# A change to a kernel

A Trainium2 kernel in Tile for eight cores. Each change is traced through the code before it is run; then its result is given, and at the end why.

## The inputs

From the reference program:

~~~python
D_MODEL = 1024
BATCH = 1
SEQ = 2048
DEPTH = 1
N_MIXERS = 2
HEAD_DIM = 64
MIX_WIDTH = 3 * D_MODEL // 4
MEM_WIDTH = D_MODEL - MIX_WIDTH
MEM_HEADS = 4
MEM_HEAD_DIM = MEM_WIDTH // MEM_HEADS
MEM_TOKENS = 256
RWKV_HEADS = MIX_WIDTH // HEAD_DIM
DECAY_LORA = 64
ICLR_LORA = 64
GATE_LORA = 128
RWKV_COLS = 3 * MIX_WIDTH + DECAY_LORA + ICLR_LORA + GATE_LORA
RWKV_IN = RWKV_COLS + MEM_WIDTH
DIFF_HEADS = MIX_WIDTH // (2 * HEAD_DIM)
DIFF_IN = 3 * MIX_WIDTH + MEM_WIDTH
D_FF = 4 * D_MODEL
N_RWKV_LAYERS = (DEPTH + N_MIXERS - 1) // N_MIXERS
N_DIFF_LAYERS = DEPTH // N_MIXERS
Q_BLOCK = 128
RMS_EPS = 1e-6
GN_EPS = 64e-5
kernel_name = "rwkv7_diffattn_alibi_memxattn_hybrid"
~~~

The reference program's inputs, by name, type and shape, before any split over the cores:

~~~text
x: bfloat16 [1, 2048, 1024]
mem: bfloat16 [1, 256, 1024]
norm_mix_g: bfloat16 [1, 1024]
norm_ffn_g: bfloat16 [1, 1024]
w_out: bfloat16 [1, 1024, 1024]
w_ff1: bfloat16 [1, 1024, 4096]
w_ff2: bfloat16 [1, 4096, 1024]
mem_norm_g: bfloat16 [1024]
w_mem_kv: bfloat16 [1024, 512]
mem_q_norm_g: bfloat16 [1, 64]
mem_k_norm_g: bfloat16 [1, 64]
rw_in: bfloat16 [1, 1024, 2816]
rw_mu: bfloat16 [1, 2560]
rw_w0: bfloat16 [1, 768]
rw_w2: bfloat16 [1, 64, 768]
rw_a0: bfloat16 [1, 768]
rw_a2: bfloat16 [1, 64, 768]
rw_g2: bfloat16 [1, 128, 768]
rw_k_k: bfloat16 [1, 768]
rw_k_a: bfloat16 [1, 768]
rw_r_k: bfloat16 [1, 12, 64]
rw_lnx_g: bfloat16 [1, 768]
rw_lnx_b: bfloat16 [1, 768]
df_in: bfloat16 [0, 1024, 2560]
df_q_norm_g: bfloat16 [0, 2, 64]
df_k_norm_g: bfloat16 [0, 2, 64]
df_lq1: bfloat16 [0, 64]
df_lk1: bfloat16 [0, 64]
df_lq2: bfloat16 [0, 64]
df_lk2: bfloat16 [0, 64]
df_subln_g: bfloat16 [0, 128]
~~~

## The kernel

This version passes the check below.

~~~python
import numpy as np
import ml_dtypes
import concourse.bass as bass
from concourse import mybir
BF = mybir.dt.bfloat16
F32 = mybir.dt.float32
A = mybir.AluOpType
AF = mybir.ActivationFunctionType
AX = mybir.AxisListType
P = 128
CW = float(np.exp(-0.5))
GROUPS = [list(range(8))]
def input_shard_spec():
    return {}
def _const_table():
    p = np.arange(128)
    q = p % 64
    c64 = np.arange(64)
    cols = []
    pos = {}
    def add(name, arr):
        pos[name] = (sum(a.shape[1] for a in cols), arr.shape[1])
        cols.append(arr.astype(np.float32))
    add("ident", np.eye(128))
    add("bones", (p[:, None] // 64) == (p[None, :] // 64))
    add("cmat", np.eye(128) - ((p[:, None] // 64) == (p[None, :] // 64)) / 64.0)
    i2 = q[:, None] == c64[None, :]
    add("i2", i2)
    st = q[:, None] < c64[None, :]
    inc = q[:, None] <= c64[None, :]
    low = q[:, None] > c64[None, :]
    add("mbt", np.concatenate([-1.0 * st, -1.0 * inc], axis=1))
    add("mkt", np.concatenate([1.0 * st, 1.0 * inc], axis=1))
    add("mab", -1.0 * low)
    def lev(m):
        return ((q[:, None] // m) % 2 == 1) & ((c64[None, :] // m) == (q[:, None] // m) - 1)
    l1 = lev(1)
    l1t = ((c64[None, :] // 1) % 2 == 1) & ((q[:, None]) == c64[None, :] - 1)
    add("m1", np.concatenate([l1, l1t], axis=1))
    add("mlev", np.concatenate([lev(m) for m in (2, 4, 8, 16, 32)], axis=1))
    rs = np.ones((128, 64))
    rs[:, 0] = 0.0
    add("reset", rs)
    add("ones", np.ones((128, 128)))
    return np.concatenate(cols, axis=1).astype(ml_dtypes.bfloat16), pos
def kernel(tc, ins, outs):
    nc = tc.nc
    out = outs[0]
    TOK = 256
    NCH = 4
    NG = 3
    HS = (slice(0, 64), slice(64, 128))
    tab, pos = _const_table()
    tab_d = nc.inline_tensor(tab, name="ctab")
    flag_np = np.ones((8, 128), np.float32)
    flag_np[0, :] = 0.0
    flag_d = nc.inline_tensor(flag_np, name="cflag")
    cst_p = tc.sbuf_pool(name="cst", bufs=1)
    wts_p = tc.sbuf_pool(name="wts", bufs=8)
    ps_p = tc.psum_pool(name="ps", bufs=1)
    cst, wts, psp = cst_p.__enter__(), wts_p.__enter__(), ps_p.__enter__()
    grp_p = tc.sbuf_pool(name="grp", bufs=2)
    grp = grp_p.__enter__()
    PB = {"z": 2, "m": 2, "c0": 1, "c1": 1, "c2": 1, "c3": 1}
    def ps(shape, dt=F32, name="ps", tag="m"):
        return psp.tile(shape, dt, tag=tag, name=name, bufs=PB[tag])
    SHARE = {}
    for names, tag, n in (
        ("sw lnk", "f2", 2), ("kp rbm", "kp", 2),
        ("xsq memt memT wlo ev", "t4", 5),
        ("hb junk pr pT lnm wpr lny Xall xh", "t2", 5),
        ("kr y", "kr", 2), ("sq ysq sqm", "sq", 2), ("rn rry", "rn", 2), ("kka g", "kka", 2),
    ):
        for nm in names.split():
            SHARE[nm] = (tag, n)
    def G(name, shape, dt=BF, bufs=2):
        tag, bufs = SHARE.get(name, (name, bufs))
        return grp.tile(list(shape), dt, tag=tag, name=name, bufs=bufs)
    def nosync(a, b):
        tc.add_manual_dep(a.ins, b.ins.name, mybir.DependencyInfo(mybir.DependencyClass.NoSync, mybir.DependencyReason.DATA), reason="table")
    pre = {}
    def act(stage, *args, **kw):
        i = nc.scalar.activation(*args, **kw)
        if stage is not None:
            nosync(i, pre[stage])
        return i
    pid_sp = nc.sync.partition_id()
    x_in = ins["x"][0]
    pre["ln0"] = nc.scalar.preload_act_table_set("natural_log_exp_and_others")
    xt = [cst.tile([P, 1024], BF, name="x%d" % a) for a in range(2)]
    xh = G("xh", (2, 1024))
    nc.gpsimd.memset(xh[:], 0.0)
    ct = cst.tile([P, tab.shape[1]], BF, name="ct")
    nc.scalar.dma_start(out=ct[:], in_=tab_d[:, :])
    for a in range(2):
        nc.sync.dma_start(out=xt[a][:], in_=x_in[bass.ds(pid_sp * TOK + a * 128, 128), :])
    xblk = x_in.rearrange("(b p) d -> b p d", p=128)
    nc.sync.dma_start(out=xh[0:1, :], in_=xblk[bass.ds((pid_sp * 2 + 15) % 16, 1), 127, :])
    def C(name):
        o, n = pos[name]
        return ct[:, o:o + n]
    ident = C("ident")
    i2 = C("i2")
    vpos = {}
    vt = [cst.tile([P, 128], BF, name="vt%d" % i) for i in range(2)]
    nrow = [0, 0]
    for i in range(2):
        nc.gpsimd.memset(vt[i][:], 0.0)
    def vload(i, name, ap, n, eng):
        vpos[name] = (i, nrow[i])
        eng.dma_start(out=vt[i][nrow[i]:nrow[i] + n, :], in_=ap)
        nrow[i] += n
    r128 = lambda ap: ap.rearrange("(j p) -> j p", p=128)
    vload(0, "gmix", r128(ins["norm_mix_g"][0]), 8, nc.scalar)
    vload(0, "mu", r128(ins["rw_mu"][0]), 20, nc.scalar)
    vload(0, "w0", r128(ins["rw_w0"][0]), 6, nc.scalar)
    vload(0, "a0", r128(ins["rw_a0"][0]), 6, nc.scalar)
    fl = cst.tile([P, 1], F32, name="fl")
    nc.sync.dma_start(out=fl[:], in_=flag_d[bass.ds(pid_sp, 1), :].rearrange("a p -> p a"))
    vload(1, "kk", r128(ins["rw_k_k"][0]), 6, nc.gpsimd)
    vload(1, "ka", r128(ins["rw_k_a"][0]), 6, nc.gpsimd)
    vload(1, "rk", ins["rw_r_k"][0].rearrange("(j two) d -> j (two d)", two=2), 6, nc.gpsimd)
    vload(1, "lg", r128(ins["rw_lnx_g"][0]), 6, nc.gpsimd)
    vload(1, "lb", r128(ins["rw_lnx_b"][0]), 6, nc.gpsimd)
    vload(1, "gffn", r128(ins["norm_ffn_g"][0]), 8, nc.gpsimd)
    vload(1, "gmem", r128(ins["mem_norm_g"]), 8, nc.gpsimd)
    for m, src in (("mq", "mem_q_norm_g"), ("mk", "mem_k_norm_g")):
        vpos[m] = (1, nrow[1])
        for hh in range(2):
            nc.gpsimd.dma_start(out=vt[1][nrow[1]:nrow[1] + 1, hh * 64:hh * 64 + 64], in_=ins[src][0:1, :])
        nrow[1] += 1
    rw = ins["rw_in"][0].rearrange("(k p) c -> p k c", p=128)
    rwt = {}
    def load_rw(g):
        t = wts.tile([P, 8, 256], BF, tag="w4k", name="rw%d" % g)
        nc.sync.dma_start(out=t[:], in_=rw[:, :, g * 256:g * 256 + 256])
        rwt[g] = t
    load_rw(9)
    w2t = cst.tile([P, 768], BF, name="w2a2")
    nc.sync.dma_start(out=w2t[0:64, :], in_=ins["rw_w2"][0])
    nc.sync.dma_start(out=w2t[64:128, :], in_=ins["rw_a2"][0])
    g2t = cst.tile([P, 768], BF, name="g2")
    for g in range(NG):
        for g0 in (3, 0, 6):
            load_rw(g0 + g)
        if g == 0:
            nc.sync.dma_start(out=g2t[:], in_=ins["rw_g2"][0])
    load_rw(10)
    memt = G("memt", (P, 2, 1024), bufs=1)
    nc.sync.dma_start(out=memt[:], in_=ins["mem"][0].rearrange("(a p) d -> p a d", p=128))
    wkv = ins["w_mem_kv"].rearrange("(k p) c -> p k c", p=128)
    wkvt = []
    for g in range(2):
        t = wts.tile([P, 8, 256], BF, tag="w4k", name="wkv%d" % g)
        nc.sync.dma_start(out=t[:], in_=wkv[:, :, g * 256:g * 256 + 256])
        wkvt.append(t)
    wov = ins["w_out"][0].rearrange("(g b p) c -> g p b c", b=2, p=128)
    wot = [None] * 4
    for g in (3, 0, 1, 2):
        t = wts.tile([P, 2, 1024], BF, tag="w4k", name="wo%d" % g)
        nc.sync.dma_start(out=t[:], in_=wov[g])
        wot[g] = t
    f1v = ins["w_ff1"][0].rearrange("(k p) c -> p k c", p=128)
    ff1t = []
    for g in range(16):
        t = wts.tile([P, 8, 256], BF, tag="w4k", name="ffa%d" % g)
        nc.sync.dma_start(out=t[:], in_=f1v[:, :, g * 256:g * 256 + 256])
        ff1t.append(t)
    vec = [None, None]
    def load_vec(i):
        pv = ps([P, nrow[i]], BF, name="pv", tag="z")
        nc.tensor.transpose(pv[:], vt[i][0:nrow[i], :], ident[0:nrow[i], 0:nrow[i]])
        v = cst.tile([P, nrow[i]], F32, name="vec%d" % i)
        nc.vector.tensor_copy(v[:], pv[:])
        vec[i] = v
    def Vr(name, n):
        i, c = vpos[name]
        return vec[i][:, c:c + n]
    def V(name, j):
        i, c = vpos[name]
        return vec[i][:, c + j:c + j + 1]
    eps = cst.tile([P, 3], F32, name="eps")
    nc.gpsimd.memset(eps[:, 0:1], 1e-6)
    nc.gpsimd.memset(eps[:, 1:2], 64e-5)
    nc.gpsimd.memset(eps[:, 2:3], float(15.0 * np.log(2.0)))
    rz = cst.tile([P, 512], BF, name="rz")
    nc.gpsimd.tensor_copy(rz[:].rearrange("p (a b) -> p a b", a=8), C("reset")[:, None, :].to_broadcast([P, 8, 64]))
    def transpose_raw(dst, src, eng):
        rows = src.shape[0]
        pt = ps([P, 8, rows], BF, name="ptr", tag="z")
        for k in range(8):
            nc.tensor.transpose(pt[:, k, :], src[:, k * 128:k * 128 + 128], ident[0:rows, 0:rows])
        if eng is nc.scalar:
            nc.scalar.copy(dst, pt[:])
        else:
            nc.vector.tensor_copy(dst, pt[:])
    def rstd_bcast(rb, src, n, stage):
        sq = G("xsq", (P, 8, n), bufs=1)
        nc.vector.tensor_tensor(sq[:], src, src, A.mult)
        pm = ps([P, n], name="pms", tag="z")
        for k in range(8):
            nc.tensor.matmul(pm[:], lhsT=C("ones"), rhs=sq[:, k, :], start=(k == 0), stop=(k == 7))
        act(stage, rb, pm[:], AF.Ln, bias=eps[:, 0:1], scale=1.0 / 1024)
        return act(stage, rb, rb, AF.Exp, scale=-0.5)
    xT = cst.tile([P, 8, 258], BF, name="xT")
    hT = cst.tile([P, 8, 258], BF, name="hT")
    rb = cst.tile([P, 258], F32, name="rb")
    transpose_raw(xT[:, :, 2:130], xt[0][:], nc.scalar)
    transpose_raw(xT[:, :, 130:258], xt[1][:], nc.vector)
    xhT = cst.tile([P, 8, 2], BF, name="xhT")
    transpose_raw(xhT[:], xh[:], nc.vector)
    nc.gpsimd.tensor_copy(xT[:, :, 1:2], xhT[:, :, 0:1])
    last_exp = rstd_bcast(rb[:, 1:258], xT[:, :, 1:258], 257, "ln0")
    load_vec(0)
    omu = cst.tile([P, 20], F32, name="omu")
    nc.vector.tensor_scalar(omu[:], Vr("mu", 20), -1.0, 1.0, A.mult, A.add)
    nc.vector.tensor_tensor(rb[:, 1:2], rb[:, 1:2], fl[:], A.mult)
    for k in range(8):
        nc.vector.scalar_tensor_tensor(hT[:, k, 1:258], xT[:, k, 1:258], V("gmix", k), rb[:, 1:258], A.mult, A.mult)
    def proj(ctile, dst):
        pz = ps([P, 257], name="pz", tag="z")
        w = rwt[ctile // 2]
        o = (ctile % 2) * 128
        for k in range(8):
            nc.tensor.matmul(pz[:], lhsT=w[:, k, o:o + 128], rhs=hT[:, k, 1:258], start=(k == 0), stop=(k == 7))
        tmp = G("sh", (P, TOK), bufs=3)
        act(None, tmp[:], pz[:, 0:TOK], AF.Copy, scale=V("mu", ctile))
        nc.vector.scalar_tensor_tensor(dst, pz[:, 1:257], omu[:, ctile:ctile + 1], tmp[:], A.mult, A.add)
    lo = cst.tile([P, 2, TOK], BF, name="lora")
    for i in range(2):
        proj(18 + i, lo[:, i, :])
    pre["sig"] = nc.scalar.preload_act_table_set("sigmoid_and_others")
    nosync(pre["sig"], last_exp)
    sigs = []
    sigs.append(act("sig", lo[0:64, 0, :], lo[0:64, 0, :], AF.Tanh))
    css, as_ = [], []
    for g in range(NG):
        pw = ps([P, 2, TOK], name="pw", tag="z")
        pw2 = ps([P, 2, TOK], name="pw2", tag="z")
        for i in range(2):
            j = 2 * g + i
            nc.tensor.matmul(pw[:, i, :], lhsT=w2t[0:64, j * 128:j * 128 + 128], rhs=lo[0:64, 0, :], start=True, stop=True)
        for i in range(2):
            j = 2 * g + i
            nc.tensor.matmul(pw2[:, i, :], lhsT=w2t[64:128, j * 128:j * 128 + 128], rhs=lo[64:128, 0, :], start=True, stop=True)
        sw = G("sw", (P, 2, TOK), F32)
        a_ = G("a", (P, 2, TOK), bufs=3)
        for i in range(2):
            sigs.append(act("sig", sw[:, i, :], pw[:, i, :], AF.Sigmoid, bias=V("w0", 2 * g + i)))
        for i in range(2):
            sigs.append(act("sig", a_[:, i, :], pw2[:, i, :], AF.Sigmoid, bias=V("a0", 2 * g + i)))
        cs = G("cs", (P, 2, TOK), F32, bufs=3)
        nc.vector.tensor_tensor_scan(cs[:].rearrange("p a b -> p (a b)"), rz[:], sw[:].rearrange("p a b -> p (a b)"), 0.0, A.mult, A.add)
        css.append(cs)
        as_.append(a_)
    sigs.append(act("sig", lo[:, 1, :], lo[:, 1, :], AF.Sigmoid))
    pre["ln1"] = nc.scalar.preload_act_table_set("natural_log_exp_and_others")
    for i in sigs:
        nosync(pre["ln1"], i)
    load_vec(1)
    oka = cst.tile([P, 6], F32, name="oka")
    nc.vector.tensor_scalar(oka[:], Vr("ka", 6), -1.0, 1.0, A.mult, A.add)
    rkb = cst.tile([P, 6, 128], BF, name="rkb")
    for j in range(6):
        nc.gpsimd.tensor_scalar(rkb[:, j, :], C("bones"), V("rk", j), None, A.mult)
    f8 = lambda t: t[:].rearrange("p j (c t) -> p (j c) t", c=NCH)
    f1 = lambda t: t[:].rearrange("p a b -> p (a b)")
    SH = (P, 2, TOK)
    SU = (P, 8, 64)
    D = [dict() for _ in range(NG)]
    def prep(g):
        d = D[g]
        k_, r_, v_ = G("k", SH), G("r", SH), G("v", SH)
        for i in range(2):
            proj(6 + 2 * g + i, k_[:, i, :])
        for i in range(2):
            proj(2 * g + i, r_[:, i, :])
        for i in range(2):
            proj(12 + 2 * g + i, v_[:, i, :])
        cs, a_ = css[g], as_[g]
        Ew = G("Ew", (P, 8, 66))
        nc.gpsimd.memset(Ew[:, :, 0:2], 1.0)
        act("ln1", Ew[:, :, 2:66], f8(cs), AF.Exp, scale=-CW)
        Ei = G("Ei", SU)
        act("ln1", Ei[:], f8(cs), AF.Exp, scale=CW)
        kr = G("kr", SH)
        for i in range(2):
            nc.vector.tensor_scalar(kr[:, i, :], k_[:, i, :], V("kk", 2 * g + i), None, A.mult)
        sq = G("sq", SH)
        nc.vector.tensor_tensor(sq[:], kr[:], kr[:], A.mult)
        pss = ps([P, 512], name="pss", tag="z")
        nc.tensor.matmul(pss[:], lhsT=C("bones"), rhs=f1(sq), start=True, stop=True)
        lnk = G("lnk", (P, 512), F32)
        nc.vector.tensor_scalar(lnk[:], pss[:], 1e-24, float(2.0 ** 30), A.max, A.mult)
        act("ln1", lnk[:], lnk[:], AF.Ln)
        rn = G("rn", SH)
        act("ln1", f1(rn), lnk[:], AF.Exp, scale=-0.5, bias=eps[:, 2:3])
        kk = G("kkn", SH)
        nc.vector.tensor_tensor(kk[:], kr[:], rn[:], A.mult)
        AR = G("AR", (P, 8, 2, 64))
        nc.vector.tensor_tensor(AR[:, :, 0, :], f8(kk), Ew[:, :, 1:65], A.mult)
        kka = G("kka", SH)
        nc.vector.tensor_tensor(kka[:], kk[:], a_[:], A.mult)
        Bt = G("Bt", SU)
        nc.vector.tensor_tensor(Bt[:], f8(kka), Ei[:], A.mult)
        nc.vector.tensor_tensor(AR[:, :, 1, :], f8(r_), Ew[:, :, 2:66], A.mult)
        for i in range(2):
            j = 2 * g + i
            nc.vector.tensor_scalar(a_[:, i, :], a_[:, i, :], V("ka", j), oka[:, j:j + 1], A.mult, A.add)
        kp = G("kp", SH)
        nc.vector.tensor_tensor(kp[:], k_[:], a_[:], A.mult)
        Kt = G("Kt", SU)
        nc.vector.tensor_tensor(Kt[:], f8(kp), Ei[:], A.mult)
        wc = G("wc", (P, 2, 8), F32)
        nc.gpsimd.tensor_copy(wc[:, 0, :], Ew[:, :, 65])
        nc.gpsimd.tensor_scalar(wc[:, 1, :], Ew[:, :, 65], -1.0, None, A.mult)
        bc = lambda i: wc[:, i, :][:, :, None].to_broadcast([P, 8, 64])
        Bh, Kh, dW = G("Bh", SU), G("Kh", SU), G("dW", SU)
        nc.gpsimd.tensor_tensor(Bh[:], Bt[:], bc(1), A.mult)
        nc.gpsimd.tensor_tensor(Kh[:], Kt[:], bc(0), A.mult)
        nc.gpsimd.tensor_tensor(dW[:], i2[:, None, :].to_broadcast([P, 8, 64]), bc(0), A.mult)
        rk = G("rkp", SH)
        nc.gpsimd.tensor_tensor(rk[:], r_[:], kp[:], A.mult)
        d.update(AR=AR, Bt=Bt, Kt=Kt, Bh=Bh, Kh=Kh, dW=dW, rk=rk, v=v_)
    ml = C("mlev").rearrange("p (a b) -> p a b", a=5)
    def scan(g):
        d = D[g]
        AR, Bt, Kt, Bh, Kh, dW, v_ = (d[n] for n in ("AR", "Bt", "Kt", "Bh", "Kh", "dW", "v"))
        vu = f8(v_)
        X3s, RKs, TMs, UU = [], [], [], []
        for jj in range(2):
            us = [4 * jj + c for c in range(4)]
            X3, RK, TM = G("X3%d" % ((2 * g + jj) % 4), (P, 4, 3, 64), bufs=1), G("RK%d" % ((2 * g + jj) % 4), (P, 4, 2, 64), bufs=1), G("TM%d" % ((2 * g + jj) % 4), (P, 4, 5, 64), bufs=1)
            p1 = ps([P, 4, 128], name="p1", tag="c%d" % ((2 * g + jj) % 4))
            for i, u in enumerate(us):
                for h in HS:
                    nc.tensor.matmul(p1[h, i, :], lhsT=Bt[h, u, :], rhs=AR[h, u, :, :], start=True, stop=True)
            nc.vector.tensor_tensor(X3[:, :, 1:3, :].rearrange("p a b c -> p a (b c)"), p1[:], C("mbt")[:, None, :].to_broadcast([P, 4, 128]), A.mult)
            p3 = ps([P, 4, 64], name="p3", tag="c%d" % ((2 * g + jj) % 4))
            for i, u in enumerate(us):
                for h in HS:
                    nc.tensor.matmul(p3[h, i, :], lhsT=AR[h, u, 0, :], rhs=Bt[h, u, :], start=True, stop=True)
            nc.vector.tensor_tensor(X3[:, :, 0, :], p3[:], C("mab")[:, None, :].to_broadcast([P, 4, 64]), A.mult)
            p2 = ps([P, 4, 128], name="p2", tag="c%d" % ((2 * g + jj) % 4))
            for i, u in enumerate(us):
                for h in HS:
                    nc.tensor.matmul(p2[h, i, :], lhsT=Kt[h, u, :], rhs=AR[h, u, :, :], start=True, stop=True)
            nc.vector.tensor_tensor(RK[:].rearrange("p a b c -> p a (b c)"), p2[:], C("mkt")[:, None, :].to_broadcast([P, 4, 128]), A.mult)
            pt = ps([P, 4, 4, 64], BF, name="pt", tag="c%d" % ((2 * g + jj) % 4))
            for i, u in enumerate(us):
                for m, src in enumerate((AR[:, u, 0, :], Bh[:, u, :], Kh[:, u, :], vu[:, u, :])):
                    for h in HS:
                        nc.tensor.transpose(pt[h, i, m, :], src[h, :], i2[h, :])
            nc.scalar.copy(TM[:, :, 1:5, :], pt[:])
            p4 = ps([P, 4, 64], name="p4", tag="c%d" % ((2 * g + jj) % 4))
            for i in range(4):
                for h in HS:
                    nc.tensor.matmul(p4[h, i, :], lhsT=RK[h, i, 0, :], rhs=TM[h, i, 4, :], start=True, stop=True)
            nc.scalar.copy(TM[:, :, 0, :], p4[:])
            X3s.append(X3); RKs.append(RK); TMs.append(TM)
        DD = []
        for jj in range(2):
            dd = G("dd%d" % ((2 * g + jj) % 4), (P, 4, 2, 64), bufs=2)
            m1 = C("m1").rearrange("p (a b) -> p a b", a=2)[:, None].to_broadcast([P, 4, 2, 64])
            nc.vector.tensor_tensor(dd[:], X3s[jj][:, :, 0:2, :], m1, A.mult)
            nc.vector.tensor_tensor(dd[:].rearrange("p a b c -> p (a b) c"), dd[:].rearrange("p a b c -> p (a b) c"), i2[:, None, :].to_broadcast([P, 8, 64]), A.add)
            DD.append(dd)
        for l in range(5):
            for jj in range(2):
                a5 = G("am%d" % ((2 * g + jj) % 4), (P, 4, 64), bufs=1)
                nc.gpsimd.tensor_tensor(a5[:], X3s[jj][:, :, 0, :], ml[:, l][:, None, :].to_broadcast([P, 4, 64]), A.mult)
                pf = ps([P, 4, 64], name="pf", tag="c%d" % ((2 * g + jj) % 4))
                for i in range(4):
                    for h in HS:
                        nc.tensor.matmul(pf[h, i, :], lhsT=a5[h, i, :], rhs=DD[jj][h, i, 1, :], start=True, stop=True)
                F = G("F%d" % ((2 * g + jj) % 4), (P, 4, 64), bufs=1)
                nc.vector.tensor_tensor(F[:], pf[:], i2[:, None, :].to_broadcast([P, 4, 64]), A.add)
                pd = ps([P, 4, 2, 64], name="pd", tag="c%d" % ((2 * g + jj) % 4))
                dd = G("dd%d" % ((2 * g + jj) % 4), (P, 4, 2, 64), bufs=2)
                for i in range(4):
                    for h in HS:
                        if l < 4:
                            nc.tensor.matmul(pd[h, i, 0, :], lhsT=F[h, i, :], rhs=DD[jj][h, i, 0, :], start=True, stop=True)
                        nc.tensor.matmul(pd[h, i, 1, :], lhsT=DD[jj][h, i, 0, :], rhs=F[h, i, :], start=True, stop=True)
                if l < 4:
                    nc.scalar.copy(dd[:], pd[:])
                else:
                    nc.scalar.copy(dd[:, :, 1, :], pd[:, :, 1, :])
                DD[jj] = dd
        Rg, PT = G("Rg", SU, bufs=3), G("PT", SU)
        for jj in range(2):
            pu = ps([P, 4, 128], name="pu", tag="c%d" % ((2 * g + jj) % 4))
            for i in range(4):
                for h in HS:
                    nc.tensor.matmul(pu[h, i, :], lhsT=DD[jj][h, i, 1, :], rhs=TMs[jj][h, i, 0:2, :], start=True, stop=True)
            U = G("U%d" % ((2 * g + jj) % 4), (P, 4, 2, 64), bufs=1)
            nc.scalar.copy(U[:].rearrange("p a b c -> p a (b c)"), pu[:])
            UU.append(U)
            prp = ps([P, 2, 4, 64], name="prp", tag="c%d" % ((2 * g + jj) % 4))
            for i in range(4):
                u = 4 * jj + i
                for h in HS:
                    nc.tensor.matmul(prp[h, 1, i, :], lhsT=U[h, i, 1, :], rhs=TMs[jj][h, i, 2, :], start=True, stop=True)
                    nc.tensor.matmul(prp[h, 0, i, :], lhsT=U[h, i, 1, :], rhs=X3s[jj][h, i, 2, :], start=True, stop=True)
            nc.vector.tensor_tensor(PT[:, 4 * jj:4 * jj + 4, :], prp[:, 1], dW[:, 4 * jj:4 * jj + 4, :], A.add)
            nc.vector.tensor_tensor(Rg[:, 4 * jj:4 * jj + 4, :], prp[:, 0], AR[:, 4 * jj:4 * jj + 4, 1, :], A.add)
        E = G("E", (P, 3, 2, 2, 64))
        mine = G("mine", (P, 2, 2, 64))
        for c in range(4):
            pe = ps([P, 2, 128], name="pe", tag="c%d" % (2 * g % 4))
            for jj in range(2):
                u = 4 * jj + c
                TM, U = TMs[jj], UU[jj]
                for h in HS:
                    if c == 0:
                        nc.tensor.matmul(pe[h, jj, :], lhsT=TM[h, c, 2, :], rhs=U[h, c, :, :], start=True, stop=False)
                        nc.tensor.matmul(pe[h, jj, 0:64], lhsT=TM[h, c, 3, :], rhs=TM[h, c, 4, :], start=False, stop=False)
                        nc.tensor.matmul(pe[h, jj, 64:128], lhsT=dW[h, u, :], rhs=i2[h, :], start=False, stop=True)
                        continue
                    nc.tensor.matmul(pe[h, jj, 0:64], lhsT=TM[h, c, 2, :], rhs=U[h, c, 0, :], start=True, stop=False)
                    nc.tensor.matmul(pe[h, jj, 0:64], lhsT=TM[h, c, 3, :], rhs=TM[h, c, 4, :], start=False, stop=False)
                    nc.tensor.matmul(pe[h, jj, 0:64], lhsT=PT[h, u, :], rhs=E[h, c - 1, jj, 0, :], start=False, stop=True)
                    if c < 3:
                        nc.tensor.matmul(pe[h, jj, 64:128], lhsT=PT[h, u, :], rhs=E[h, c - 1, jj, 1, :], start=True, stop=True)
                    else:
                        nc.tensor.matmul(pe[h, jj, 64:128], lhsT=E[h, c - 1, jj, 1, :], rhs=PT[h, u, :], start=True, stop=True)
            dst = (E[:, c] if c < 3 else mine[:]).rearrange("p a b c -> p a (b c)")
            if c % 2:
                nc.vector.tensor_copy(dst, pe[:])
            else:
                nc.scalar.copy(dst, pe[:])
        ev = G("ev", (P, 8, 256), bufs=3)
        with tc.collective(replica_groups=GROUPS, shared_outs=[ev[:]], sems=1) as cc:
            (recv,) = cc.sems
            cc.remote_dma_broadcast_einops(ev[:], mine[:].rearrange("p a b c -> p (a b c)"), remote_sem=recv, repeat="R p f -> S p R f")
            cc.wait_inc(recv, 16, acquire=[ev[:]])
        d.update(ev=ev, E=E, Rg=Rg, X3s=X3s, RKs=RKs, TMs=TMs, UU=UU)
    def local_out(g):
        d = D[g]
        E, Rg = d["E"], d["Rg"]
        Gm = G("Gm", (P, 2, 3, 64), bufs=3)
        pg = ps([P, 2, 3, 64], name="pg")
        for jj in range(2):
            for c in range(1, 4):
                for h in HS:
                    nc.tensor.matmul(pg[h, jj, c - 1, :], lhsT=E[h, c - 1, jj, 1, :], rhs=Rg[h, 4 * jj + c, :], start=True, stop=True)
        nc.scalar.copy(Gm[:], pg[:])
        Yl = G("Yl", SU, bufs=3)
        for jj in range(2):
            py = ps([P, 4, 64], name="py")
            for c in range(4):
                u = 4 * jj + c
                for h in HS:
                    nc.tensor.matmul(py[h, c, :], lhsT=d["UU"][jj][h, c, 0, :], rhs=d["X3s"][jj][h, c, 2, :], start=True, stop=False)
                    if c:
                        nc.tensor.matmul(py[h, c, :], lhsT=E[h, c - 1, jj, 0, :], rhs=Rg[h, u, :], start=False, stop=False)
                    nc.tensor.matmul(py[h, c, :], lhsT=d["TMs"][jj][h, c, 4, :], rhs=d["RKs"][jj][h, c, 1, :], start=False, stop=True)
            nc.scalar.copy(Yl[:, 4 * jj:4 * jj + 4, :], py[:])
        g_, gl, bvg = G("g", SH), G("gl", SH, bufs=3), G("bvg", SH, bufs=3)
        pgt = ps([P, 2, TOK], name="pgt")
        for i in range(2):
            j = 2 * g + i
            nc.tensor.matmul(pgt[:, i, :], lhsT=g2t[:, j * 128:j * 128 + 128], rhs=lo[:, 1, :], start=True, stop=True)
        nc.scalar.copy(g_[:], pgt[:])
        for i in range(2):
            nc.gpsimd.tensor_scalar(gl[:, i, :], g_[:, i, :], V("lg", 2 * g + i), None, A.mult)
        pb = ps([P, 2, TOK], name="pb")
        for i in range(2):
            nc.tensor.matmul(pb[:, i, :], lhsT=rkb[:, 2 * g + i, :], rhs=d["rk"][:, i, :], start=True, stop=True)
        nc.vector.tensor_tensor(bvg[:], pb[:], d["v"][:], A.mult)
        for i in range(2):
            nc.vector.scalar_tensor_tensor(bvg[:, i, :], bvg[:, i, :], V("lb", 2 * g + i), g_[:, i, :], A.add, A.mult)
        d.update(Gm=Gm, Yl=Yl, gl=gl, bvg=bvg)
    mix = cst.tile([P, 8, TOK], BF, name="mix")
    pid_v = nc.vector.partition_id()
    def chain(g):
        d = D[g]
        ev = d["ev"]
        Xall = G("Xall", (P, 8, 128))
        nc.gpsimd.memset(Xall[:, 0, :], 0.0)
        for t in range(7):
            e = ev[:, t, :].rearrange("p (j b k) -> p j b k", j=2, b=2)
            dst = Xall[:, t + 1, :].rearrange("p (j k) -> p j k", j=2)
            if t == 0:
                nc.vector.tensor_copy(dst, e[:, :, 0, :])
                continue
            px = ps([P, 2, 64], name="px")
            for jj in range(2):
                for h in HS:
                    nc.tensor.matmul(px[h, jj, :], lhsT=e[h, jj, 1, :], rhs=Xall[h, t, jj * 64:jj * 64 + 64], start=True, stop=True)
            nc.vector.tensor_tensor(dst, px[:], e[:, :, 0, :], A.add)
        xin = G("xin", (P, 128))
        nc.vector.tensor_copy(xin[:], Xall[:, bass.ds(pid_v, 1), :].rearrange("p a b -> p (a b)"))
        py = ps([P, 2, 4, 64], name="pyx")
        for jj in range(2):
            for h in HS:
                nc.tensor.matmul(py[h, jj, 0, :], lhsT=xin[h, jj * 64:jj * 64 + 64], rhs=d["Rg"][h, 4 * jj, :], start=True, stop=True)
                nc.tensor.matmul(py[h, jj, 1:4, :], lhsT=xin[h, jj * 64:jj * 64 + 64], rhs=d["Gm"][h, jj, :, :], start=True, stop=True)
        y = G("y", (P, 512))
        nc.vector.tensor_tensor(y[:], py[:].rearrange("p a b c -> p (a b c)"), f1(d["Yl"]), A.add)
        pc = ps([P, 512], name="pc")
        nc.tensor.matmul(pc[:], lhsT=C("cmat"), rhs=y[:], start=True, stop=True)
        sq = G("ysq", (P, 512))
        nc.scalar.activation(sq[:], pc[:], AF.Square)
        pvr = ps([P, 512], name="pvr")
        nc.tensor.matmul(pvr[:], lhsT=C("bones"), rhs=sq[:], start=True, stop=True)
        ln = G("lny", (P, 512), F32)
        act("ln1", ln[:], pvr[:], AF.Ln, bias=eps[:, 1:2], scale=1.0 / 64)
        rr = G("rry", (P, 512))
        act("ln1", rr[:], ln[:], AF.Exp, scale=-0.5)
        nc.vector.tensor_tensor(rr[:], rr[:], f1(d["gl"]), A.mult)
        nc.vector.tensor_tensor(y[:], pc[:], rr[:], A.mult)
        nc.vector.tensor_tensor(mix[:, 2 * g:2 * g + 2, :].rearrange("p a b -> p (a b)"), y[:], f1(d["bvg"]), A.add)
    def split_weights(w, gname, name):
        lo_ = G("wlo", (P, 8, 256), bufs=1)
        for k4 in range(4):
            pr = G("wpr", (P, 2, 256), F32)
            ks = slice(k4 * 2, k4 * 2 + 2)
            gb = Vr(gname, 8)[:, ks][:, :, None].to_broadcast([P, 2, 256])
            nc.gpsimd.tensor_tensor(pr[:], w[:, ks, :], gb, A.mult)
            nc.gpsimd.tensor_copy(w[:, ks, :], pr[:])
            nc.gpsimd.tensor_tensor(lo_[:, ks, :], pr[:], w[:, ks, :], A.subtract)
        return lo_
    kmem = cst.tile([P, 2, 256], F32, name="kmem")
    vmem = cst.tile([P, 2, 256], BF, name="vmem")
    qn = cst.tile([P, 2, TOK], F32, name="qn")
    def qk_proj(dst, w, wlo, src, scale, gname):
        pk = ps([P, 2, 256], name="pk")
        for c in range(2):
            for k in range(8):
                for ww in (w, wlo):
                    nc.tensor.matmul(pk[:, c, :], lhsT=ww[:, k, c * 128:c * 128 + 128], rhs=src(k), start=(k == 0 and ww is w), stop=(k == 7 and ww is wlo))
        nc.vector.tensor_tensor(dst[:], pk[:], scale[:, None, :].to_broadcast([P, 2, 256]), A.mult)
        kf = dst[:].rearrange("p a b -> p (a b)")
        sq = G("sqm", (P, 512))
        nc.scalar.activation(sq[:], kf, AF.Square)
        pq = ps([P, 512], name="pq")
        nc.tensor.matmul(pq[:], lhsT=C("bones"), rhs=sq[:], start=True, stop=True)
        ln = G("lnm", (P, 512), F32, bufs=1)
        act("ln1", ln[:], pq[:], AF.Ln, bias=eps[:, 0:1], scale=1.0 / 64)
        act("ln1", ln[:], ln[:], AF.Exp, scale=-0.5)
        nc.vector.scalar_tensor_tensor(kf, kf, V(gname, 0), ln[:], A.mult, A.mult)
    def mem_kv():
        memT = G("memT", (P, 8, 256), bufs=1)
        for a in range(2):
            transpose_raw(memT[:, :, a * 128:a * 128 + 128], memt[:, a, :], nc.scalar)
        rbm = G("rbm", (P, 256), F32, bufs=1)
        rstd_bcast(rbm[:], memT[:], 256, "ln1")
        wlo = split_weights(wkvt[0], "gmem", "wklo")
        qk_proj(kmem, wkvt[0], wlo, lambda k: memT[:, k, :], rbm, "mk")
        for k in range(8):
            nc.vector.scalar_tensor_tensor(memT[:, k, :], memT[:, k, :], V("gmem", k), rbm[:], A.mult, A.mult)
        pvv = ps([P, 2, 256], name="pvv")
        for a in range(2):
            for k in range(8):
                nc.tensor.matmul(pvv[:, a, :], lhsT=memT[:, k, a * 128:a * 128 + 128], rhs=wkvt[1][:, k, :], start=(k == 0), stop=(k == 7))
        nc.scalar.copy(vmem[:], pvv[:])
    def mem_attn():
        for a in range(2):
            ts = slice(a * 128, a * 128 + 128)
            pr = G("pr", (P, 4, 256), bufs=1)
            sums = G("sums", (P, 4), F32)
            for hp in range(2):
                h = HS[hp]
                psc = ps([P, 2, 256], name="psc")
                for c in range(2):
                    nc.tensor.matmul(psc[:, c, :], lhsT=qn[h, c, ts], rhs=kmem[h, c, :], start=True, stop=True)
                mx = G("mx", (P, 2), F32)
                nc.vector.reduce_max(mx[:], psc[:], axis=AX.X)
                nc.vector.tensor_scalar(mx[:], mx[:], -0.125, None, A.mult)
                for c in range(2):
                    act("ln1", pr[:, 2 * c + hp, :], psc[:, c, :], AF.Exp, bias=mx[:, c:c + 1], scale=0.125, accum_out=sums[:, 2 * c + hp:2 * c + hp + 1])
            rs = G("rs", (P, 4), F32)
            nc.vector.reciprocal(rs[:], sums[:])
            for hd in range(4):
                nc.vector.tensor_scalar(pr[:, hd, :], pr[:, hd, :], rs[:, hd:hd + 1], None, A.mult)
            ptp = ps([P, 8, 128], BF, name="ptp")
            for hd in range(4):
                for m in range(2):
                    nc.tensor.transpose(ptp[:, hd * 2 + m, :], pr[:, hd, m * 128:m * 128 + 128], ident)
            pT = G("pT", (P, 8, 128), bufs=1)
            nc.scalar.copy(pT[:], ptp[:])
            po = ps([P, 2, 128], name="po")
            for hd in range(4):
                o = HS[hd % 2]
                for m in range(2):
                    nc.tensor.matmul(po[o, hd // 2, :], lhsT=vmem[:, m, hd * 64:hd * 64 + 64], rhs=pT[:, hd * 2 + m, :], start=(m == 0), stop=(m == 1))
            nc.scalar.copy(mix[:, 6:8, ts], po[:])
    prep(0)
    scan(0)
    prep(1)
    scan(1)
    local_out(0)
    prep(2)
    scan(2)
    local_out(1)
    chain(0)
    qlo = split_weights(rwt[10], "gmix", "wqlo")
    qk_proj(qn, rwt[10], qlo, lambda k: xT[:, k, 2:258], rb[:, 2:258], "mq")
    mem_kv()
    mem_attn()
    local_out(2)
    chain(1)
    chain(2)
    rst = cst.tile([P, 2], F32, name="rst")
    ss = cst.tile([P, 4], F32, name="ss")
    h2T = hT
    pos_ = {}
    korder = [6, 7, 0, 1, 2, 3, 4, 5]
    for a in range(2):
        for n in range(2):
            po = ps([P, 512], name="pwo", tag=("z", "z", "c0", "c1")[2 * a + n])
            pos_[a, n] = po
            for k in korder[:6]:
                nc.tensor.matmul(po[:], lhsT=mix[:, k, a * 128:a * 128 + 128], rhs=wot[k // 2][:, k % 2, n * 512:n * 512 + 512], start=(k == 6), stop=False)
    for a in range(2):
        x2 = xt[a]
        for n in range(2):
            po = pos_[a, n]
            for k in korder[6:]:
                nc.tensor.matmul(po[:], lhsT=mix[:, k, a * 128:a * 128 + 128], rhs=wot[k // 2][:, k % 2, n * 512:n * 512 + 512], start=False, stop=(k == 5))
            nc.vector.tensor_tensor(x2[:, n * 512:n * 512 + 512], po[:], x2[:, n * 512:n * 512 + 512], A.add)
        junk = G("junk", (P, 1024), bufs=1)
        nc.scalar.activation(junk[:], x2[:], AF.Square, accum_out=ss[:, a:a + 1])
        act("ln1", ss[:, 2 + a:3 + a], ss[:, a:a + 1], AF.Ln, bias=eps[:, 0:1], scale=1.0 / 1024)
        act("ln1", rst[:, a:a + 1], ss[:, 2 + a:3 + a], AF.Exp, scale=-0.5)
        hb = G("hb", (P, 1024))
        nc.vector.tensor_scalar(hb[:], x2[:], rst[:, a:a + 1], None, A.mult)
        pt = ps([P, 8, 128], BF, name="pth", tag="c%d" % (2 + a))
        for k in range(8):
            nc.tensor.transpose(pt[:, k, :], hb[:, k * 128:k * 128 + 128], ident)
        nc.vector.tensor_tensor(h2T[:, :, 2 + a * 128:130 + a * 128], pt[:], Vr("gffn", 8)[:, :, None].to_broadcast([P, 8, 128]), A.mult)
    grp_p.__exit__(None, None, None)
    fin_p = tc.sbuf_pool(name="fin", bufs=1)
    fin = fin_p.__enter__()
    f2v = ins["w_ff2"][0].rearrange("(g b p) (q c) -> q g p b c", b=8, p=128, c=256)
    ff2t = {}
    for q in range(4):
        for b in range(4):
            t = fin.tile([P, 8, 256], BF, name="ffb%d_%d" % (q, b))
            nc.sync.dma_start(out=t[:], in_=f2v[q, b])
            ff2t[q, b] = t
    uT = fin.tile([P, 32, TOK], BF, name="uT")
    for b in range(16):
        pu = ps([P, 2, TOK], name="pf1", tag="c%d" % (b % 4))
        for i in range(2):
            for k in range(8):
                nc.tensor.matmul(pu[:, i, :], lhsT=ff1t[b][:, k, i * 128:i * 128 + 128], rhs=h2T[:, k, 2:258], start=(k == 0), stop=(k == 7))
        rl = fin.tile([P, 512], BF, tag="rl", name="rl", bufs=3)
        nc.scalar.activation(rl[:], pu[:].rearrange("p a b -> p (a b)"), AF.Relu)
        nc.vector.tensor_tensor(uT[:, 2 * b:2 * b + 2, :].rearrange("p a b -> p (a b)"), rl[:], rl[:], A.mult)
    ov = out[0].rearrange("(r a p) d -> p r a d", a=2, p=128)
    for q in range(4):
        yo = fin.tile([P, 2, 256], BF, tag="yo", name="yo", bufs=2)
        acc = [ps([P, 256], name="pf2_%d" % a, tag="zm"[q % 2]) for a in range(2)]
        for f in range(32):
            for a in range(2):
                nc.tensor.matmul(acc[a][:], lhsT=uT[:, f, a * 128:a * 128 + 128], rhs=ff2t[q, f // 8][:, f % 8, :], start=(f == 0), stop=(f == 31))
        for a in range(2):
            nc.vector.tensor_tensor(yo[:, a, :], acc[a][:], xt[a][:, q * 256:q * 256 + 256], A.add)
        gat = fin.tile([P, 8, 512], BF, tag="gat", name="gat", bufs=3)
        with tc.collective(replica_groups=GROUPS, shared_outs=[gat[:]], sems=1) as cc:
            (recv,) = cc.sems
            cc.remote_dma_broadcast_einops(gat[:], yo[:].rearrange("p a b -> p (a b)"), remote_sem=recv, repeat="R p f -> S p R f")
            cc.wait_inc(recv, 16, acquire=[gat[:]])
        for a in range(2):
            nc.sync.dma_start(out=ov[:, :, a, q * 256:q * 256 + 256], in_=gat[:, :, a * 256:a * 256 + 256])
    fin_p.__exit__(None, None, None)
    ps_p.__exit__(None, None, None)
    wts_p.__exit__(None, None, None)
    cst_p.__exit__(None, None, None)
~~~

## The check

Each version is built for the chip and then run in the instruction-level simulator with its race detector on. The run must end, and the outputs must be finite and agree with the reference within bounds. A version can fail by a data race, a semaphore race, a deadlock, NaN or inf, wrong values, a read of memory that it has not written, or a refusal by the build. The simulator fills memory that was never written with NaN and refuses most reads of bytes that still belong to an earlier tile. Tile gives a tile its slot at its first write; tiles of one tag take their slots in the order in which the code first writes them, while other ready work may be reordered; a deadlock over slots is found when the kernel is built.

## Change 1, to the kernel above

~~~diff
--- before.py
+++ after.py
@@ -61,14 +61,14 @@
     cst, wts, psp = cst_p.__enter__(), wts_p.__enter__(), ps_p.__enter__()
     grp_p = tc.sbuf_pool(name="grp", bufs=2)
     grp = grp_p.__enter__()
-    PB = {"z": 2, "m": 2, "c0": 1, "c1": 1, "c2": 1, "c3": 1}
+    PB = {"z": 2, "m": 1, "x": 1, "c0": 1, "c1": 1, "c2": 1, "c3": 1}
     def ps(shape, dt=F32, name="ps", tag="m"):
         return psp.tile(shape, dt, tag=tag, name=name, bufs=PB[tag])
     SHARE = {}
     for names, tag, n in (
-        ("sw lnk", "f2", 2), ("kp rbm", "kp", 2),
-        ("xsq memt memT wlo ev", "t4", 5),
-        ("hb junk pr pT lnm wpr lny Xall xh", "t2", 5),
+        ("sw lnk lny", "f2", 2), ("kp rbm", "kp", 2),
+        ("xsq memt memT whi wlo ev", "t4", 5),
+        ("hb junk pr pT lnm xh wpr", "t2", 4),
         ("kr y", "kr", 2), ("sq ysq sqm", "sq", 2), ("rn rry", "rn", 2), ("kka g", "kka", 2),
     ):
         for nm in names.split():
@@ -140,11 +140,10 @@
     nc.sync.dma_start(out=w2t[0:64, :], in_=ins["rw_w2"][0])
     nc.sync.dma_start(out=w2t[64:128, :], in_=ins["rw_a2"][0])
     g2t = cst.tile([P, 768], BF, name="g2")
-    for g in range(NG):
-        for g0 in (3, 0, 6):
-            load_rw(g0 + g)
-        if g == 0:
-            nc.sync.dma_start(out=g2t[:], in_=ins["rw_g2"][0])
+    for g in (3, 0, 6):
+        load_rw(g)
+    for g in (4, 1, 7):
+        load_rw(g)
     load_rw(10)
     memt = G("memt", (P, 2, 1024), bufs=1)
     nc.sync.dma_start(out=memt[:], in_=ins["mem"][0].rearrange("(a p) d -> p a d", p=128))
@@ -154,6 +153,9 @@
         t = wts.tile([P, 8, 256], BF, tag="w4k", name="wkv%d" % g)
         nc.sync.dma_start(out=t[:], in_=wkv[:, :, g * 256:g * 256 + 256])
         wkvt.append(t)
+    nc.sync.dma_start(out=g2t[:], in_=ins["rw_g2"][0])
+    for g in (5, 2, 8):
+        load_rw(g)
     wov = ins["w_out"][0].rearrange("(g b p) c -> g p b c", b=2, p=128)
     wot = [None] * 4
     for g in (3, 0, 1, 2):
@@ -210,7 +212,15 @@
     xhT = cst.tile([P, 8, 2], BF, name="xhT")
     transpose_raw(xhT[:], xh[:], nc.vector)
     nc.gpsimd.tensor_copy(xT[:, :, 1:2], xhT[:, :, 0:1])
-    last_exp = rstd_bcast(rb[:, 1:258], xT[:, :, 1:258], 257, "ln0")
+    sqx = G("xsq", (P, 8, 258))
+    pm = ps([P, 257], name="pms", tag="z")
+    for sl in (slice(130, 258), slice(1, 130)):
+        nc.vector.tensor_tensor(sqx[:, :, sl], xT[:, :, sl], xT[:, :, sl], A.mult)
+    for sl in (slice(130, 258), slice(1, 130)):
+        for k in range(8):
+            nc.tensor.matmul(pm[:, sl.start - 1:sl.stop - 1], lhsT=C("ones"), rhs=sqx[:, k, sl], start=(k == 0), stop=(k == 7))
+    act("ln0", rb[:, 1:258], pm[:], AF.Ln, bias=eps[:, 0:1], scale=1.0 / 1024)
+    last_exp = act("ln0", rb[:, 1:258], rb[:, 1:258], AF.Exp, scale=-0.5)
     load_vec(0)
     omu = cst.tile([P, 20], F32, name="omu")
     nc.vector.tensor_scalar(omu[:], Vr("mu", 20), -1.0, 1.0, A.mult, A.add)
@@ -229,14 +239,29 @@
     lo = cst.tile([P, 2, TOK], BF, name="lora")
     for i in range(2):
         proj(18 + i, lo[:, i, :])
+    f8 = lambda t: t[:].rearrange("p j (c t) -> p (j c) t", c=NCH)
+    f1 = lambda t: t[:].rearrange("p a b -> p (a b)")
+    SH = (P, 2, TOK)
+    SU = (P, 8, 64)
+    D = [dict() for _ in range(NG)]
+    def projs(g):
+        k_, r_, v_ = G("k", SH), G("r", SH), G("v", SH)
+        for i in range(2):
+            proj(6 + 2 * g + i, k_[:, i, :])
+        for i in range(2):
+            proj(2 * g + i, r_[:, i, :])
+        for i in range(2):
+            proj(12 + 2 * g + i, v_[:, i, :])
+        D[g].update(k=k_, r=r_, v=v_)
+    projs(0)
     pre["sig"] = nc.scalar.preload_act_table_set("sigmoid_and_others")
     nosync(pre["sig"], last_exp)
     sigs = []
     sigs.append(act("sig", lo[0:64, 0, :], lo[0:64, 0, :], AF.Tanh))
     css, as_ = [], []
     for g in range(NG):
-        pw = ps([P, 2, TOK], name="pw", tag="z")
-        pw2 = ps([P, 2, TOK], name="pw2", tag="z")
+        pw = ps([P, 2, TOK], name="pw", tag="c%d" % g)
+        pw2 = ps([P, 2, TOK], name="pw2", tag=("c3", "m", "x")[g])
         for i in range(2):
             j = 2 * g + i
             nc.tensor.matmul(pw[:, i, :], lhsT=w2t[0:64, j * 128:j * 128 + 128], rhs=lo[0:64, 0, :], start=True, stop=True)
@@ -263,20 +288,9 @@
     rkb = cst.tile([P, 6, 128], BF, name="rkb")
     for j in range(6):
         nc.gpsimd.tensor_scalar(rkb[:, j, :], C("bones"), V("rk", j), None, A.mult)
-    f8 = lambda t: t[:].rearrange("p j (c t) -> p (j c) t", c=NCH)
-    f1 = lambda t: t[:].rearrange("p a b -> p (a b)")
-    SH = (P, 2, TOK)
-    SU = (P, 8, 64)
-    D = [dict() for _ in range(NG)]
     def prep(g):
         d = D[g]
-        k_, r_, v_ = G("k", SH), G("r", SH), G("v", SH)
-        for i in range(2):
-            proj(6 + 2 * g + i, k_[:, i, :])
-        for i in range(2):
-            proj(2 * g + i, r_[:, i, :])
-        for i in range(2):
-            proj(12 + 2 * g + i, v_[:, i, :])
+        k_, r_, v_ = d["k"], d["r"], d["v"]
         cs, a_ = css[g], as_[g]
         Ew = G("Ew", (P, 8, 66))
         nc.gpsimd.memset(Ew[:, :, 0:2], 1.0)
@@ -321,7 +335,7 @@
         nc.gpsimd.tensor_tensor(dW[:], i2[:, None, :].to_broadcast([P, 8, 64]), bc(0), A.mult)
         rk = G("rkp", SH)
         nc.gpsimd.tensor_tensor(rk[:], r_[:], kp[:], A.mult)
-        d.update(AR=AR, Bt=Bt, Kt=Kt, Bh=Bh, Kh=Kh, dW=dW, rk=rk, v=v_)
+        d.update(AR=AR, Bt=Bt, Kt=Kt, Bh=Bh, Kh=Kh, dW=dW, rk=rk)
     ml = C("mlev").rearrange("p (a b) -> p a b", a=5)
     def scan(g):
         d = D[g]
@@ -429,12 +443,16 @@
                 nc.vector.tensor_copy(dst, pe[:])
             else:
                 nc.scalar.copy(dst, pe[:])
+        d.update(mine=mine, E=E, Rg=Rg, X3s=X3s, RKs=RKs, TMs=TMs, UU=UU)
+    def exchange(g):
+        d = D[g]
+        mine = d["mine"]
         ev = G("ev", (P, 8, 256), bufs=3)
         with tc.collective(replica_groups=GROUPS, shared_outs=[ev[:]], sems=1) as cc:
             (recv,) = cc.sems
             cc.remote_dma_broadcast_einops(ev[:], mine[:].rearrange("p a b c -> p (a b c)"), remote_sem=recv, repeat="R p f -> S p R f")
             cc.wait_inc(recv, 16, acquire=[ev[:]])
-        d.update(ev=ev, E=E, Rg=Rg, X3s=X3s, RKs=RKs, TMs=TMs, UU=UU)
+        d["ev"] = ev
     def local_out(g):
         d = D[g]
         E, Rg = d["E"], d["Rg"]
@@ -484,25 +502,25 @@
             if t == 0:
                 nc.vector.tensor_copy(dst, e[:, :, 0, :])
                 continue
-            px = ps([P, 2, 64], name="px")
+            px = ps([P, 2, 64], name="px", tag="x")
             for jj in range(2):
                 for h in HS:
                     nc.tensor.matmul(px[h, jj, :], lhsT=e[h, jj, 1, :], rhs=Xall[h, t, jj * 64:jj * 64 + 64], start=True, stop=True)
             nc.vector.tensor_tensor(dst, px[:], e[:, :, 0, :], A.add)
         xin = G("xin", (P, 128))
         nc.vector.tensor_copy(xin[:], Xall[:, bass.ds(pid_v, 1), :].rearrange("p a b -> p (a b)"))
-        py = ps([P, 2, 4, 64], name="pyx")
+        py = ps([P, 2, 4, 64], name="pyx", tag="x")
         for jj in range(2):
             for h in HS:
                 nc.tensor.matmul(py[h, jj, 0, :], lhsT=xin[h, jj * 64:jj * 64 + 64], rhs=d["Rg"][h, 4 * jj, :], start=True, stop=True)
                 nc.tensor.matmul(py[h, jj, 1:4, :], lhsT=xin[h, jj * 64:jj * 64 + 64], rhs=d["Gm"][h, jj, :, :], start=True, stop=True)
         y = G("y", (P, 512))
         nc.vector.tensor_tensor(y[:], py[:].rearrange("p a b c -> p (a b c)"), f1(d["Yl"]), A.add)
-        pc = ps([P, 512], name="pc")
+        pc = ps([P, 512], name="pc", tag="x")
         nc.tensor.matmul(pc[:], lhsT=C("cmat"), rhs=y[:], start=True, stop=True)
         sq = G("ysq", (P, 512))
         nc.scalar.activation(sq[:], pc[:], AF.Square)
-        pvr = ps([P, 512], name="pvr")
+        pvr = ps([P, 512], name="pvr", tag="x")
         nc.tensor.matmul(pvr[:], lhsT=C("bones"), rhs=sq[:], start=True, stop=True)
         ln = G("lny", (P, 512), F32)
         act("ln1", ln[:], pvr[:], AF.Ln, bias=eps[:, 1:2], scale=1.0 / 64)
@@ -511,25 +529,25 @@
         nc.vector.tensor_tensor(rr[:], rr[:], f1(d["gl"]), A.mult)
         nc.vector.tensor_tensor(y[:], pc[:], rr[:], A.mult)
         nc.vector.tensor_tensor(mix[:, 2 * g:2 * g + 2, :].rearrange("p a b -> p (a b)"), y[:], f1(d["bvg"]), A.add)
-    def split_weights(w, gname, name):
-        lo_ = G("wlo", (P, 8, 256), bufs=1)
+    def split_weights(w, gname):
+        hi, lo_ = G("whi", (P, 8, 256)), G("wlo", (P, 8, 256))
+        for k in range(8):
+            act(None, hi[:, k, :], w[:, k, :], AF.Copy, scale=V(gname, k))
         for k4 in range(4):
             pr = G("wpr", (P, 2, 256), F32)
             ks = slice(k4 * 2, k4 * 2 + 2)
-            gb = Vr(gname, 8)[:, ks][:, :, None].to_broadcast([P, 2, 256])
-            nc.gpsimd.tensor_tensor(pr[:], w[:, ks, :], gb, A.mult)
-            nc.gpsimd.tensor_copy(w[:, ks, :], pr[:])
-            nc.gpsimd.tensor_tensor(lo_[:, ks, :], pr[:], w[:, ks, :], A.subtract)
-        return lo_
+            nc.gpsimd.tensor_tensor(pr[:], w[:, ks, :], Vr(gname, 8)[:, ks][:, :, None].to_broadcast([P, 2, 256]), A.mult)
+            nc.gpsimd.tensor_tensor(lo_[:, ks, :], pr[:], hi[:, ks, :], A.subtract)
+        return hi, lo_
     kmem = cst.tile([P, 2, 256], F32, name="kmem")
     vmem = cst.tile([P, 2, 256], BF, name="vmem")
     qn = cst.tile([P, 2, TOK], F32, name="qn")
-    def qk_proj(dst, w, wlo, src, scale, gname):
+    def qk_proj(dst, ws, src, scale, gname):
         pk = ps([P, 2, 256], name="pk")
         for c in range(2):
             for k in range(8):
-                for ww in (w, wlo):
-                    nc.tensor.matmul(pk[:, c, :], lhsT=ww[:, k, c * 128:c * 128 + 128], rhs=src(k), start=(k == 0 and ww is w), stop=(k == 7 and ww is wlo))
+                for i in range(2):
+                    nc.tensor.matmul(pk[:, c, :], lhsT=ws[i][:, k, c * 128:c * 128 + 128], rhs=src(k), start=(k == 0 and i == 0), stop=(k == 7 and i == 1))
         nc.vector.tensor_tensor(dst[:], pk[:], scale[:, None, :].to_broadcast([P, 2, 256]), A.mult)
         kf = dst[:].rearrange("p a b -> p (a b)")
         sq = G("sqm", (P, 512))
@@ -546,8 +564,7 @@
             transpose_raw(memT[:, :, a * 128:a * 128 + 128], memt[:, a, :], nc.scalar)
         rbm = G("rbm", (P, 256), F32, bufs=1)
         rstd_bcast(rbm[:], memT[:], 256, "ln1")
-        wlo = split_weights(wkvt[0], "gmem", "wklo")
-        qk_proj(kmem, wkvt[0], wlo, lambda k: memT[:, k, :], rbm, "mk")
+        qk_proj(kmem, split_weights(wkvt[0], "gmem"), lambda k: memT[:, k, :], rbm, "mk")
         for k in range(8):
             nc.vector.scalar_tensor_tensor(memT[:, k, :], memT[:, k, :], V("gmem", k), rbm[:], A.mult, A.mult)
         pvv = ps([P, 2, 256], name="pvv")
@@ -562,7 +579,7 @@
             sums = G("sums", (P, 4), F32)
             for hp in range(2):
                 h = HS[hp]
-                psc = ps([P, 2, 256], name="psc")
+                psc = ps([P, 2, 256], name="psc", tag="z")
                 for c in range(2):
                     nc.tensor.matmul(psc[:, c, :], lhsT=qn[h, c, ts], rhs=kmem[h, c, :], start=True, stop=True)
                 mx = G("mx", (P, 2), F32)
@@ -574,13 +591,13 @@
             nc.vector.reciprocal(rs[:], sums[:])
             for hd in range(4):
                 nc.vector.tensor_scalar(pr[:, hd, :], pr[:, hd, :], rs[:, hd:hd + 1], None, A.mult)
-            ptp = ps([P, 8, 128], BF, name="ptp")
+            ptp = ps([P, 8, 128], BF, name="ptp", tag="z")
             for hd in range(4):
                 for m in range(2):
                     nc.tensor.transpose(ptp[:, hd * 2 + m, :], pr[:, hd, m * 128:m * 128 + 128], ident)
             pT = G("pT", (P, 8, 128), bufs=1)
             nc.scalar.copy(pT[:], ptp[:])
-            po = ps([P, 2, 128], name="po")
+            po = ps([P, 2, 128], name="po", tag="z")
             for hd in range(4):
                 o = HS[hd % 2]
                 for m in range(2):
@@ -588,19 +605,23 @@
             nc.scalar.copy(mix[:, 6:8, ts], po[:])
     prep(0)
     scan(0)
+    projs(1)
     prep(1)
+    qk_proj(qn, split_weights(rwt[10], "gmix"), lambda k: xT[:, k, 2:258], rb[:, 2:258], "mq")
+    mem_kv()
+    exchange(0)
     scan(1)
+    exchange(1)
+    projs(2)
     local_out(0)
     prep(2)
     scan(2)
+    exchange(2)
+    chain(0)
     local_out(1)
-    chain(0)
-    qlo = split_weights(rwt[10], "gmix", "wqlo")
-    qk_proj(qn, rwt[10], qlo, lambda k: xT[:, k, 2:258], rb[:, 2:258], "mq")
-    mem_kv()
     mem_attn()
+    chain(1)
     local_out(2)
-    chain(1)
     chain(2)
     rst = cst.tile([P, 2], F32, name="rst")
     ss = cst.tile([P, 4], F32, name="ss")
@@ -652,7 +673,7 @@
     ov = out[0].rearrange("(r a p) d -> p r a d", a=2, p=128)
     for q in range(4):
         yo = fin.tile([P, 2, 256], BF, tag="yo", name="yo", bufs=2)
-        acc = [ps([P, 256], name="pf2_%d" % a, tag="zm"[q % 2]) for a in range(2)]
+        acc = [ps([P, 256], name="pf2_%d" % a, tag=("z", "c%d" % (2 * (q // 2 % 2) + a))[q % 2]) for a in range(2)]
         for f in range(32):
             for a in range(2):
                 nc.tensor.matmul(acc[a][:], lhsT=uT[:, f, a * 128:a * 128 + 128], rhs=ff2t[q, f // 8][:, f % 8, :], start=(f == 0), stop=(f == 31))
~~~

### Trace

**Step 1. The diff, hunk by hunk.**
- `PB`: `m` goes from 2 banks to 1, and `x` is new with 1. `z`=2 and `c0`..`c3` stay.
- `SHARE`: `lny` moves to `f2` (2 slots); `whi` joins `t4` (5); `t2` drops to 4; `Xall` falls back to its own tag with 2.
- Loads: the order in `w4k` (8 slots) becomes rw9, 3, 0, 6, 4, 1, 7, 10, wkv0, wkv1, 5, 2, 8, wo.
- First rstd: inlined over two column slices into one `pm`.
- `projs(g)` is split from `prep`; `projs(0)` runs before the sigmoids.
- `pw`, `pw2`: tags `c0`..`c2` and `c3`, `m`, `x`.
- `exchange(g)` is split from `scan`.
- `chain`: `px`, `pyx`, `pc`, `pvr` move to tag `x`.
- `split_weights` returns `hi, lo_`; `qk_proj` takes the pair.
- `mem_attn`: `psc`, `ptp`, `po` on `z`. The call order changes. The last `acc` pair uses `z` or `c` tags.

**Step 2. PSUM and SBUF space.**
PSUM is 2+1+1+4 = 8 banks, and the Trainium skill's PSUM page gives 8 banks of 2 KiB. The count is full and legal.

SBUF, per partition, rounded to 32 B:
- `cst` adds up to 33248 B (xt 4096, ct 1408 columns = 2816, xT and hT 8256, mix 4096, kmem+vmem+qn 5120, w2t+g2t+rkb 4608, the rest 4256).
- `wts` is 8×4096 = 32768 B.
- `grp` shared tags: f2 4096, kp 2048, t4 5×4128 = 20640, t2 8192, and kr/sq/rn/kka 8192, giving 43168.
- `grp` projection and prep tags (sh, a, cs, k/r/v, Ew, Ei, kkn, AR, Bt, Kt, wc, Bh/Kh/dW, rkp): 39616.
- `grp` scan tags (X3, RK, TM, dd, am, F, Rg, PT, U, E, mine): 46080.
- `grp` output tags (Gm, Yl, gl, bvg, Xall, xin, sums/mx/rs): 16320. The group total is 145184.

The sum is 211200 B against about 208 KiB, so about 1,600 B remain. The `xsq` tile of 8×258×2 = 4128 B rounds to the same slot as the former 4112 B.

**Step 3. The two-slice rstd.**
The first slice, 130..257, writes `pm` columns 129..256 with eight matmuls. The second, 1..129, writes columns 0..128. Does the second `start` spoil the first? It clears bits over the bank but not data, and the first group is already complete. All 257 columns are written before the Ln. `sqx` column 0 is never written and never read.

**Step 4. `w4k`.**
Eight loads fill the slots. wkv0 takes the slot of rw9 after `proj(18+i)`; wkv1, rw5 and rw2 take those of rw3, rw0 and rw6 after `projs(0)`; rw8 takes that of rw4 after `projs(1)`. `projs(2)` needs rw5, rw2 and rw8, and each of them waits only on earlier work. No cycle.

**Step 5. `t4` and `t2`.**
`t4` order is memt, sqx, whi, wlo, memT, xsq, whi, wlo, ev0, ev1, ev2. The sixth takes the slot of sqx, which dies after `pm`. The seventh and eighth take memt's and the first whi's or wlo's, which die with the transposes and the q projection. When ev0 comes, at most memT, xsq, whi and wlo are live. Three evs then fit. `t2` holds xh, then wpr tiles and lnm, each dying within its own helper, so 4 slots suffice.

**Step 6. Names and the moved reads.**
`V("gmix", k)` is in vec 0, and `load_vec(0)` precedes it; `gmem` is in vec 1, loaded before `prep(0)`. `d["k"]`, `d["r"]`, `d["v"]` come from `projs(g)`, called before each `prep(g)`. `d["mine"]` is set by `scan` before `exchange`. GpSimd operands in `split_weights` are all SBUF, so its PSUM ban is not touched.

**Step 7. `v` with 2 slots.**
Does `projs(2)` lock against `local_out(0)`? v2 needs v0's slot, whose last reader is `nc.vector.tensor_tensor(bvg[:], pb[:], d["v"][:], A.mult)`, later in the code. That reader needs `m`, `rkb`, and `rk` of group 0, none of which depends on v2. Only two `z` tiles can sit waiting for v2, and `local_out` uses `m`. Ready later work may be placed first, so the line does not form a cycle.

**Step 8. Tag `m` with one bank.**
In `local_out`, pg is copied to Gm, each py to Yl, pgt to `g_`, and pb to bvg before the next tile is needed. In `qk_proj`, pk is last read by the scale multiply into `dst`, and pq is computed from `dst`. `pvv` follows alone. One bank is enough here.

**Step 9. Tag `x` with one bank, in `chain`.**
Each px is consumed by its add into Xall before the next; pyx is consumed by the add into `y`. Then:
- `pc = ps([P, 512], name="pc", tag="x")` is written by the `cmat` matmul and takes the only bank.
- `nc.scalar.activation(sq[:], pc[:], AF.Square)` reads it.
- `pvr = ps([P, 512], name="pvr", tag="x")` is written by the `bones` matmul on `sq`.
- `ln` reads pvr, `rr` comes from `ln`, and then `nc.vector.tensor_tensor(y[:], pc[:], rr[:], A.mult)` reads pc again.

Is pc dead when pvr is first written? No, since the last line is still to come. The pvr matmul waits for pc's release; pc's release waits for the multiply into `y`; that waits for `rr`, which waits for `ln`, which waits for the pvr matmul. `PB["x"]` is 1, so there is no second bank. In the earlier version both tiles had tag `m` with 2 banks, which let them coexist. Reordering cannot help, since every edge is a data or slot dependency inside `chain(0)`.

**Step 10. Remaining places.**
In `mem_attn`, psc dies after its two Exps, ptp after the copy to pT, and po after the copy to mix; two `z` banks serve. The closing `acc` pairs use z, (c0, c1), z, (c2, c3), one bank each, and never hold two tiles in a one-bank tag. In the sigmoid loop the six tiles use six different tags and are read before `scan(0)` needs them.

**Step 11. Weighing.**
The cycle of step 9 holds on every schedule and is met when slots are assigned, before any simulated value or race could matter. The tight SBUF total fits by about 1,600 B and ranks as a minor risk. The forecast is a deadlock over the single `x` bank between `pc` and `pvr`, found at build.

Verdict before the run: it deadlocks (chance of passing: 2 in 100).

### Result

The version deadlocked.

~~~text
concourse.bass_interp.DeadlockException: Deadlock detected!
Tile pvr_2862 (needed by I-2863, InstMatmult from kernel.py::524) is waiting for a slot of tag 'x' of pool 'ps' (bufs=1); all of that tag's slots are held by pc_2858.
Tile ffa5_190 (needed by I-191, InstDMACopy from kernel.py::169) is waiting for a slot of tag 'w4k' of pool 'wts' (bufs=8); all of that tag's slots are held by ffa0_180, ffa1_182, ffa2_184, ffa3_186, ffa4_188, wo0_174, wo1_176, wo2_178.
If the tiles on a line above must be live at the same time, raise bufs= for their tag or give some of them another tag.
Core 0, ins I-193, InstDMACopy from kernel.py::169 deadlocked waiting for instruction I-191, InstDMACopy from kernel.py::169 to start in instruction I-193
Core 0, ins I-195, InstDMACopy from kernel.py::169 deadlocked waiting for instruction I-193, InstDMACopy from kernel.py::169 to start in instruction I-195
Core 0, ins I-211, InstDMACopy from kernel.py::169 deadlocked waiting for instruction I-209, InstDMACopy from kernels/tile_own_1
~~~

## Trying a fix

Step 9 found it: `pvr_2862`, needed by I-2863, waits on tag 'x' (bufs=1), held by `pc_2858`. The `ffa5_190` line is knock-on; the message is cut. The repair must give `pvr` another bank, and `m` needs no ninth.

~~~diff
--- before.py
+++ after.py
@@ -521,5 +521,5 @@
         sq = G("ysq", (P, 512))
         nc.scalar.activation(sq[:], pc[:], AF.Square)
-        pvr = ps([P, 512], name="pvr", tag="x")
+        pvr = ps([P, 512], name="pvr", tag="m")
         nc.tensor.matmul(pvr[:], lhsT=C("bones"), rhs=sq[:], start=True, stop=True)
         ln = G("lny", (P, 512), F32)
~~~

With `pvr` on `m`, the Ln reads it and frees it while `pc` keeps the `x` bank until the multiply into `y`. PSUM stays at 8 banks. Each `m` tile of `local_out(1)` and `local_out(2)` now queues behind a `pvr`, but no `pvr` depends on a later `m` tile, so no new cycle forms. What remains is a fault hidden so far, such as the two-slice `pm` group order or the tight SBUF total; both look minor. Chance of passing: 86 in 100.

The patched version passed the check.

The run confirms that `pvr` on `m` cures the deadlock and that no second fault was hidden behind it; the patched version was not run on a chip. It gives up one piece of the change: `chain` again shares tag `m`, so the `m` tiles of `local_out(1)` wait for the `pvr` of `chain(0)`, and those of `local_out(2)` for that of `chain(1)`.

## Why change 1 failed

The deciding rule is in the message: a tile waits for a slot of its tag while all of that tag's slots are held, and `PB` gives tag `x` a single bank. The multiply into `y` reads `pc` and needs `rr`, which is computed from `pvr`, so `pc` and `pvr` must be live at the same time, and one bank cannot hold both. Before the change `pc` and `pvr` had the default tag `m` with 2 banks, which protected them.

On a chip. The build stops while the instructions are being ordered, so no program exists and nothing reaches a chip.

The trace in hindsight. The forecast was right. Step 9 decided it, and Step 11 placed it rightly in the build.

The sums of Step 2 recount to 33248 + 32768 + 145184 = 211200 B, and of the about 208 KiB about 1,600 B remain. The 1408 columns of the table, the eight banks and the load order of Step 4 hold too.

The list for `t2` in Step 5 is incomplete: `pr` and `pT` of `mem_attn` and `junk` and `hb` of the closing loop use that tag as well. At most two of them have to be live at once, so the 4 slots still suffice.

Step 7 rests on ready later work, the multiply into `bvg` in `local_out(0)`, being placed ahead of the first write of the third `v`. The patched version keeps that order, as well as the tight space, the two-slice `pm`, the `t4` and `t2` slots and `mem_attn` on `z`, so those doubts are settled for the check.

To carry over. When PSUM tiles move to a tag with fewer banks, follow each tile to its last read, and ask whether that read depends on a later tile of the same tag. If it does, both must be live at once and need separate banks. If it does not, and nothing that the read needs waits behind that later tile for a slot or by a fixed order, a read that merely stands later in the code can be placed before the later tile's first write, as with `v` in Step 7.
